# A change to a kernel

A Trainium2 kernel in raw Bass. Each change is traced through the code before it is run; then its result is given, and at the end why.

## The inputs

From the reference program:

~~~python
D_MODEL = 2048
BATCH = 1
SEQ = 256
DEPTH = 1
DEC_BATCH = 8
DEC_SEQ = 1
PAST_LEN = 2048
PAGE_SIZE = 128
HEAD_DIM = 64
N_HEADS_A = 16
N_KV_A = 2
G_A = N_HEADS_A // N_KV_A
N_HEADS_B = 16
D_A = N_HEADS_A * HEAD_DIM
D_B = N_HEADS_B * HEAD_DIM
D_MIX = D_A + D_B
D_IN = D_A + 2 * N_KV_A * HEAD_DIM + 3 * D_B
WINDOW_A = 128
DILATIONS = ((128, 1), (512, 4), (2048, 16))
WINDOW_B_MAX = 2048
ROT_DIM = HEAD_DIM // 4
ROPE_THETA = 500000.0
D_FF = 5632
CONV_W = 3
BLOCK = 128
EPS = 1e-6
NEG = -1e30
kernel_name = 'hymba_swa_sink_dilated_convffn_step'
_drawn_inputs = setup_inputs
def setup_inputs(seed: int = 0) -> dict:
    key = jax.random.key(seed)
    ks = jax.random.split(key, 24)
    def nrm(k, shape, scale):
        return jax.random.normal(k, shape, jnp.float32) * scale
    na = min(WINDOW_A, PAST_LEN)
    nbf = min(WINDOW_B_MAX, PAST_LEN)
    return {
        'x_prompt': nrm(ks[0], (BATCH, SEQ, D_MODEL), 1.0),
        'x_sample': nrm(ks[1], (DEC_BATCH, DEC_SEQ, D_MODEL), 1.0),
        'cache_a_k': nrm(ks[2], (DEPTH, DEC_BATCH, na, N_KV_A, HEAD_DIM), 1.0),
        'cache_a_v': nrm(ks[3], (DEPTH, DEC_BATCH, na, N_KV_A, HEAD_DIM), 1.0),
        'cache_b_k': nrm(ks[4], (DEPTH, DEC_BATCH, nbf, N_HEADS_B, HEAD_DIM), 1.0),
        'cache_b_v': nrm(ks[5], (DEPTH, DEC_BATCH, nbf, N_HEADS_B, HEAD_DIM), 1.0),
        'state_conv': nrm(ks[6], (DEPTH, DEC_BATCH, CONV_W - 1, D_FF), 1.0),
        'w_in': nrm(ks[7], (DEPTH, D_MODEL, D_IN), D_MODEL ** -0.5),
        'w_out': nrm(ks[8], (DEPTH, D_MIX, D_MODEL), D_MIX ** -0.5),
        'attn_sinks': nrm(ks[9], (DEPTH, N_KV_A, G_A), 0.5),
        'g_out_a': 1.0 + nrm(ks[10], (DEPTH, D_A), 0.05),
        'g_out_b': 1.0 + nrm(ks[11], (DEPTH, D_B), 0.05),
        'g_pre_mix': 1.0 + nrm(ks[12], (DEPTH, D_MODEL), 0.05),
        'g_post_mix': 1.0 + nrm(ks[13], (DEPTH, D_MODEL), 0.05),
        'g_pre_ffn': 1.0 + nrm(ks[14], (DEPTH, D_MODEL), 0.05),
        'g_post_ffn': 1.0 + nrm(ks[15], (DEPTH, D_MODEL), 0.05),
        'w_gate': nrm(ks[16], (DEPTH, D_MODEL, D_FF), D_MODEL ** -0.5),
        'w_up': nrm(ks[17], (DEPTH, D_MODEL, D_FF), D_MODEL ** -0.5),
        'conv_w': nrm(ks[18], (DEPTH, CONV_W, D_FF), CONV_W ** -0.5),
        'conv_b': nrm(ks[19], (DEPTH, D_FF), 0.02),
        'w_down': nrm(ks[20], (DEPTH, D_FF, D_MODEL), D_FF ** -0.5),
    }
def setup_inputs(seed=0):
    import zlib
    import numpy as np
    out = dict(_drawn_inputs(seed))
    spreads = {}
    factors = {'attn_sinks': 4.401, 'conv_b': 4.979}
    for name, (base, spread) in spreads.items():
        noise = np.random.default_rng([zlib.crc32(name.encode()), seed]).standard_normal(out[name].shape)
        drawn = base * np.exp(spread * noise) if base else spread * noise
        out[name] = __import__('jax').numpy.asarray(drawn.astype(out[name].dtype))
    for name, factor in factors.items():
        out[name] = (out[name] * factor).astype(out[name].dtype)
    return out
~~~

## The kernel

This version passes the check below. Parts that the changes do not touch are left out, as marked.

~~~python
from contextlib import ExitStack
import numpy as np
import concourse.bass as bass
from concourse import mybir
F32 = mybir.dt.float32
F32R = mybir.dt.float32r
ALU = mybir.AluOpType
ACT = mybir.ActivationFunctionType
AX = mybir.AxisListType
P = 128
D_MODEL, D_FF = 2048, 5632
HD, H_A, KV_A, H_B = 64, 16, 2, 16
SEQ, NDEC, PAST = 256, 8, 2048
TOK = SEQ + NDEC
ROW = 320
ROT, THETA, EPS = 16, 500000.0, 1e-6
SCALE = HD ** -0.5
WINDOW_A = 128
DILATIONS = ((128, 1), (512, 4), (2048, 16))
NEG = 1e30
MT = D_MODEL // P
OT = 8
FT = D_FF // P
CH = 1024
RING = 4
G_IN = 17
G_OUT = D_MODEL // 256
G_FF = D_FF // 256
N_IN, N_OUTA, N_OUTB, N_GU, N_DOWN = G_IN * 4, G_OUT * 2, G_OUT * 2, G_FF * 8, 2 * FT
CHUNKS = N_IN + N_OUTA + N_OUTB + N_GU + N_DOWN
SUMS = MT // 2
OUT_V = 6
STEPS = N_IN + N_OUTA
N_ATT = STEPS
B_OUTB = STEPS
B_GU = B_OUTB + N_OUTB
B_DOWN = B_GU + N_GU
KEYS_B = 320
KB = KEYS_B + 1
KA = WINDOW_A + 1
KSPLIT_B = ((0, 128), (128, 256), (256, KB))
KSPLIT_A = ((0, 65), (65, KA))
C_GPM, C_GQM, C_GPF, C_GQF = 0, 16, 32, 48
C_GOUT = 64
C_SINK = 80
C_SROW = C_SINK + H_A
C_CW = C_SROW + 1
C_CB = C_CW + 3 * FT
C_ST = C_CB + FT
N_PAR = C_ST + FT * 16
T_COS, T_SIN, T_MA, T_MB, T_MD = 0, TOK, 2 * TOK, 2 * TOK + 384, 2 * TOK + 768
N_TAB = T_MD + KB
SWAP = list(range(8, 16)) + list(range(0, 8)) + list(range(16, 32))
def groups_in():
    order = [("kvA", 0, 4)] + [("qA", t, t) for t in range(4)]
    for t in range(4):
        order += [("qB", t, 5 + t), ("kB", t, 9 + t), ("vB", t, 13 + t)]
    return order
GROUPS = groups_in()
GI = {(kind, t): gi for gi, (kind, t, _) in enumerate(GROUPS)}
PAIRS = 16
FIRST = 8
WARM = 13
X_PARTS = ((0, 2), (2, 4), (4, 8), (8, 12), (12, 16))
def part_in(n):
    return (n % 2, n // 2) if n < FIRST else (n // 4, n % 4)
def group_end(gi):
    if gi < 2:
        return FIRST - 1 + gi
    return 4 * (gi + 1) if gi < G_IN else N_IN + 2 * (gi - G_IN + 1)
def make_plan():
    plan = {n: [] for n in range(-1, N_ATT + 1)}
    add = lambda n, *s: plan[n].append(s)
# ... lines 74 to 110 left out
PLAN = make_plan()
MISC = [s for n in sorted(PLAN) for s in PLAN[n]
        if s[0] in ("ss", "ss2", "vtr", "vdx", "vdec", "aS", "aR", "aV", "aO", "bS", "bR", "bV", "bO", "N", "NF")]
def misc(kind, *args):
    return MISC.index((kind,) + args)
class Line:
    def __init__(self, eng, sem):
        self.eng, self.sem, self.n, self.at = eng, sem, 0, 0
    def do(self, ins):
        ins.then_inc(self.sem, 1)
        self.n += 1
        return self.n
    def need(self, n):
        self.eng.wait_ge(self.sem, self.at + n)
    def step(self, ins):
        self.need(self.do(ins))
    def loop(self, i, per):
        self.at, self.start, self.per = i * per, self.n, per
    def end(self, trips):
        assert self.n - self.start == self.per
        self.at = 0
        self.n = self.start + trips * self.per
def build(nc, d):
    ctx = ExitStack()
    with ctx:
        def sem(name):
            return ctx.enter_context(nc.semaphore(name))
        def sb(name, shape, dt=F32, into=ctx):
            return into.enter_context(nc.sbuf_tensor(name, shape, dt))
        xT = sb("xT", [P, MT, TOK])
# ... lines 141 to 144 left out
        ident = sb("ident", [P, P])
        ones = sb("ones", [P, P])
        eps = sb("eps", [P, 1])
        rB = sb("rB", [P, TOK])
        rms = sb("rms", [P, TOK])
# ... lines 150 to 152 left out
        ysq = sb("ysq", [P, MT, ROW])[:, :, 0:TOK]
        with ExitStack() as over:
            hl = sb("hl", [P, MT, ROW], F32R, over)[:, :, 0:TOK]
        yT = sb("yT", [P, MT, ROW])[:, :, 0:TOK]
        with ExitStack() as att:
            def sa(name, shape, dt=F32):
                return sb(name, shape, dt, att)
# ... lines 160 to 181 left out
            PT = sa("PT", [P, 2, 384])
# ... lines 183 to 196 left out
        NU = SEQ + 2 + 3 * NDEC
        with ExitStack() as ffn:
# ... lines 199 to 202 left out
            U = sb("U", [P, 2, NU], F32, ffn)
# ... lines 204 to 209 left out
        def per_head(c):
            return small[:, c:c + 8].rearrange("p (t a b) -> p t a b", t=2, a=2)
# ... lines 212 to 217 left out
        ps = ctx.enter_context(nc.psum_tensor("ps", [P, 8, 512], F32))
        B_S, B_T, B_M = 4, 6, 7
# ... lines 220 to 251 left out
        qsel_ready = sem("qsel_ready")
        norm_a = sem("norm_a")
        squares_ready = sem("squares_ready")
        o_normed, oh_ready, o1_ready, o2_ready = sem("o_normed"), sem("oh_ready"), sem("o1_ready"), sem("o2_ready")
        aq_ready = sem("aq_ready")
        a_min, a_exp, a_p, aV_done = sem("a_min"), sem("a_exp"), sem("a_p"), sem("aV_done")
        b_exp, b_rec = sem("b_exp"), sem("b_rec")
        ysq_ready, ysq_used = sem("ysq_ready"), sem("ysq_used")
        x1_ready, h2h_ready, h2l_ready = sem("x1_ready"), sem("h2h_ready"), sem("h2l_ready")
        sum_ready = sem("sum_ready")
        rB_ready = sem("rB_ready")
        state_ready, u_ready, tap_ready, conv_ready = (sem(n) for n in ("state_ready", "u_ready", "tap_ready", "conv_ready"))
        u_kept = sem("u_kept")
        gelu_ready, up_taken, g_ready, gh_ready, gl_ready = (
            sem(n) for n in ("gelu_ready", "up_taken", "g_ready", "gh_ready", "gl_ready"))
        down_done = sem("down_done")
        down_v = sem("down_v")
        out_ready = [sem(f"out_ready{c}") for c in range(MT // 2)]
        ysq2_ready = sem("ysq2_ready")
        quarters_ready, part_ready, rP_ready = sem("quarters_ready"), sem("part_ready"), sem("rP_ready")
        yg_ready, sqx_ready = sem("yg_ready"), sem("sqx_ready")
        stored, other_stored = sem("stored"), sem("other_stored")
        dve_line, act_line, pool_line = sem("dve_line"), sem("act_line"), sem("pool_line")
        block = ctx.enter_context(nc.Block())
        def chunk(base, i, per, j):
            return i * per + (base + j), (base + j) % RING, i * (per // RING) + (base + j) // RING
        def vn_free(t):
            return 8 + 2 * (t - 2) + 2
        @block.sync
        def _(sp):
            def load(c, src):
                n, slot, _ = c
                if not isinstance(n, int) or n >= RING:
                    sp.wait_ge(lo_ready, n - (RING - 1))
                sp.dma_start(raw[:, slot], src).then_inc(raw_landed[slot], 16)
            def load_x(c):
                k0, k1 = X_PARTS[c]
                sp.dma_start(xT[:, k0:k1], d["x"][:, k0:k1]).then_inc(x_landed[c], 16)
            def load_in(n):
                g, c = part_in(n)
                load(chunk(n, 0, 4, 0), d["w_in"][GROUPS[g][2], c])
            w0 = d["w_in"][GROUPS[0][2], 0]
            load_x(0)
            sp.dma_start(raw[:, 0, 0:CH // 2], w0[:, 0:CH // 2]).then_inc(half_landed, 16)
            load_x(1)
            sp.dma_start(raw[:, 0, CH // 2:CH], w0[:, CH // 2:CH]).then_inc(raw_landed[0], 16)
            load_in(1)
            load_x(2)
            load_in(2)
            load_x(3)
            load_in(3)
            load_x(4)
            load_in(4)
            load_in(5)
            sp.dma_start(tab[:, 0:2 * TOK], d["tab"][:, 0:2 * TOK]).then_inc(angles_landed, 16)
            load_in(6)
            load_in(7)
            sp.dma_start(ident[:], d["ident"]).then_inc(tab_landed, 16)
            sp.dma_start(tab[:, 2 * TOK:], d["tab"][:, 2 * TOK:]).then_inc(tab_landed, 16)
            load_in(8)
            load_in(9)
            sp.dma_start(par[:, C_CW:], d["par"][:, C_CW:]).then_inc(par_landed, 16)
            for n in range(10, N_IN):
                load_in(n)
            with sp.Fori(0, (N_OUTA + N_OUTB) // 4) as i:
                for j in range(4):
                    load(chunk(N_IN, i, 4, j), d["w_out"][i * 4 + j])
            for c in range(4):
                load(chunk(B_GU, 0, 8, 2 * c), d["w_gate"][c])
                load(chunk(B_GU, 0, 8, 2 * c + 1), d["w_up"][c])
            with sp.Fori(0, G_FF - 1) as i:
                for j in range(4):
                    load(chunk(B_GU + 8, i, 8, j), d["w_gate"][i * 4 + (4 + j)])
                for j in range(4):
                    load(chunk(B_GU + 8, i, 8, 4 + j), d["w_up"][i * 4 + (4 + j)])
            with sp.Fori(0, N_DOWN // 4) as i:
                for j in range(4):
                    load(chunk(B_DOWN, i, 4, j), d["w_down"][i * 4 + j])
            for jj in (0, 1, 6, 2, 3, 4, 7, 5):
                sp.wait_ge(out_ready[jj], 1)
                sp.dma_start(d["out_y"][:, 2 * jj:2 * jj + 2], yT[:, 2 * jj:2 * jj + 2]).then_inc(stored, 16)
            sp.wait_ge(stored, 16 * (MT // 2))
        @block.scalar
        def _(act):
            line = Line(act, act_line)
            def split(c):
                n, slot, lap = c
                act.wait_ge(raw_landed[slot], lap * 16 + 16)
                if not isinstance(n, int) or n >= RING:
                    act.wait_ge(weights_used, n - (RING - 1))
                nc.scalar.copy(wh[:, slot], raw[:, slot]).then_inc(hi_ready, 1)
            def free_misc(ins):
                ins.then_inc(misc_free, 1)
            def stage(kind, *a):
                if kind == "ss":
                    act.wait_ge(misc_ready, misc(kind, *a) + 1)
                    free_misc(nc.scalar.copy(rms[:], ps[:, B_M, 0:TOK]))
                elif kind == "ss2":
                    act.wait_ge(misc_ready, misc(kind, *a) + 1)
                    act.wait_ge(const_ready, 1)
                    free_misc(nc.scalar.activation(rms[:], ps[:, B_M, 0:TOK], ACT.Sqrt, bias=eps[:],
                                                   scale=1.0 / (32 * D_MODEL)))
                elif kind == "vtr":
                    T, = a
# ... lines 356 to 358 left out
                    if T == 4:
                        nc.scalar.copy(vnA[:], ps[:, B_M, 0:256].rearrange("p (b c) -> p b c", b=2)).then_inc(misc_free, 1)
                    else:
                        nc.scalar.copy(vn[:, T % 2], ps[:, B_M].rearrange("p (b c) -> p b c", b=2)).then_inc(misc_free, 1)
                elif kind == "vdec":
                    act.wait_ge(misc_ready, misc(kind) + 1)
                    nc.scalar.copy(vdec[:], ps[0:NDEC, B_M, 0:P]).then_inc(misc_free, 1)
                elif kind == "vdx":
                    t, = a
                    act.wait_ge(misc_ready, misc(kind, *a) + 1)
                    if t:
                        act.wait_ge(Vk_full, 16 * 2 * t)
                    nc.scalar.copy(v8[:], ps[0:NDEC, B_M, 0:256]).then_inc(misc_free, 1)
                elif kind == "S":
                    p, = a
                    for h in range(2):
# ... lines 375 to 379 left out
                        nc.scalar.activation(Sm[:, hd % 4, P:384], Sm[:, hd % 4, P:384], ACT.Exp, scale=-1.0,
                                             bias=m[:, 1:2], accum_out=ll[:, p % 2, h, 1:2]).then_inc(exp_ready, 1)
                    if p < 8:
                        act.wait_ge(sinkarg_ready, p + 1)
                        nc.scalar.activation(es[:, p % 2], es[:, p % 2], ACT.Exp).then_inc(sinkexp_ready, 1)
                elif kind == "T":
                    p, h = a
                    act.wait_ge(pt_ready, 2 * p + h + 1)
                    if p:
                        act.wait_ge(pv_ready, p)
                    nc.scalar.copy(PT[:, h], ps[:, B_T, 0:384]).then_inc(pt_copied, 1)
                elif kind == "O":
                    p, = a
# ... lines 393 to 400 left out
                elif kind == "aR":
                    act.wait_ge(misc_ready, misc(kind, *a) + 1)
                    line.do(nc.scalar.copy(aPT[0:65, 0:128], ps[0:65, B_M, 0:128]))
                    nc.scalar.copy(aPT[0:64, 128:256], ps[0:64, B_M, 128:256]).then_inc(misc_free, 1)
                elif kind == "aV":
                    act.wait_ge(misc_ready, misc(kind, *a) + 1)
                    nc.scalar.copy(oR[:], ps[:, B_M, 0:256]).then_inc(misc_free, 1)
                elif kind == "bS":
                    u, = a
                    act.wait_ge(misc_free, misc(kind, *a) + 1)
                    if u:
                        act.wait_ge(misc_ready, misc("bR", u - 1) + 1)
                    nc.scalar.activation(bP[:], bP[:], ACT.Exp, scale=-1.0, bias=bmn, accum_out=bl).then_inc(b_exp, 1)
                elif kind == "bR":
                    act.wait_ge(misc_ready, misc(kind, *a) + 1)
                    line.do(nc.scalar.copy(pT[:, 0:256], ps[:, B_M, 0:256]))
                    nc.scalar.copy(pT[0:65, 256:384], ps[0:65, B_M, 256:384]).then_inc(misc_free, 1)
                elif kind == "bV":
                    u, = a
                    act.wait_ge(misc_ready, misc(kind, *a) + 1)
                    act.wait_ge(b_rec, u + 1)
                    nc.scalar.activation(oR[:], ps[:, B_M, 0:256], ACT.Copy, scale=bri[u % 2]).then_inc(misc_free, 1)
                elif kind == "bO":
                    u, = a
# ... lines 425 to 443 left out
                elif kind == "NF":
                    X, = a
# ... lines 446 to 459 left out
            def high(c):
                act.wait_ge(x_landed[c], 16)
                for j in range(*X_PARTS[c]):
                    nc.scalar.activation(hh[:, j], xT[:, j], ACT.Copy,
                                         scale=par[:, C_GPM + j:C_GPM + j + 1]).then_inc(xh_ready, 1)
            def square_x(q):
                nc.scalar.activation(xsq[:, 4 * q:4 * q + 4], xT[:, 4 * q:4 * q + 4], ACT.Square).then_inc(xsq_act, 1)
            high(0)
            act.wait_ge(half_landed, 16)
            nc.scalar.copy(wh[:, 0, 0:CH // 2], raw[:, 0, 0:CH // 2]).then_inc(half_hi, 1)
            high(1)
            act.wait_ge(raw_landed[0], 16)
            nc.scalar.copy(wh[:, 0, CH // 2:CH], raw[:, 0, CH // 2:CH]).then_inc(hi_ready, 1)
            split(chunk(0, 0, 4, 1))
            high(2)
# ... lines 475 to 489 left out
            with act.Fori(0, G_OUT // 2) as i:
                line.loop(i, 2)
                for g in range(2):
# ... lines 493 to 495 left out
                    act.wait_ge(ysq_used, i * 2 + (g + 1))
                    nc.scalar.activation(sq[:], yT[:, bass.ds(i * 4 + 2 * g, 2)], ACT.Square).then_inc(ysq_ready, 1)
                    act.wait_ge(ysq_ready, i * 2 + (g + 1))
                    for k in range(2):
# ... lines 500 to 505 left out
            line.end(G_OUT // 2)
            act.wait_ge(sum_ready, 1)
            nc.scalar.activation(rms[:], ps[:, B_M, 0:TOK], ACT.Sqrt, bias=eps[:], scale=1.0 / D_MODEL).then_inc(norm_a, 1)
            for jj in range(MT // 2):
                act.wait_ge(x1_ready, jj + 1)
                for j in (2 * jj, 2 * jj + 1):
                    nc.scalar.activation(hh[:, j], xT[:, j], ACT.Copy,
                                         scale=par[:, C_GPF + j:C_GPF + j + 1]).then_inc(h2h_ready, 1)
                nc.scalar.activation(sqx[:, 2 * jj:2 * jj + 2], xT[:, 2 * jj:2 * jj + 2], ACT.Square).then_inc(sqx_ready, 1)
                if jj:
                    split(chunk(B_GU, 0, 8, jj + 2))
            split(chunk(B_GU, 0, 8, 10))
            act.wait_ge(sum_ready, 2)
            nc.scalar.copy(rms[:], ps[:, B_M, 0:TOK]).then_inc(norm_a, 1)
            split(chunk(B_GU, 0, 8, 11))
            act.wait_ge(sum_ready, 3)
            nc.scalar.activation(rms[:], ps[:, 6, 0:TOK], ACT.Sqrt, bias=eps[:],
                                 scale=1.0 / (32 * D_MODEL)).then_inc(norm_a, 1)
            def ffn_gate(i, at):
                for j in {0: (), 1: (6,)}.get(at, (3, 4, 5, 6)):
                    split(chunk(B_GU, i, 8, j))
                act.wait_ge(u_ready, i + 1)
                for k in range(2):
                    nc.scalar.activation(cv[:, k], U[:, k, 0:NU - 2], ACT.Identity,
                                         scale=par[:, bass.ds(i * 2 + (C_CW + k), 1)],
                                         bias=par[:, bass.ds(i * 2 + (C_CB + k), 1)]).then_inc(tap_ready, 1)
                split(chunk(B_GU, i, 8, 12 if at == 0 else 7))
                act.wait_ge(conv_ready, i + 1)
# ... lines 534 to 537 left out
                act.wait_ge(g_ready, i + 1)
                nc.scalar.copy(gh[:, bass.ds(i * 2, 2)], up[:]).then_inc(gh_ready, 1)
            ffn_gate(0, 0)
            ffn_gate(1, 1)
            line.loop(0, 1)
            with act.Fori(0, G_FF - 2) as i:
                line.loop(i, 1)
                ffn_gate(i + 2, 2)
            line.end(G_FF - 2)
            line.step(nc.scalar.activation(sq[:, 0, 0:1], eps[:], ACT.Sqrt))
            for half in range(2):
                with act.Fori(0, FT // 4 - half) as i:
                    for j in range(4):
                        split(chunk(B_DOWN + FT * half, i, 4, j + 3))
                if half == 1:
                    split(chunk(B_DOWN + FT, FT // 4 - 1, 4, 3))
                for m in range(8):
                    if m < 7:
                        act.wait_ge(down_done, 7 * half + m + 1)
                    else:
                        act.wait_ge(weights_used, B_DOWN + FT * (half + 1))
                    nc.scalar.activation(ysq[:, 8 * half + m], ps[:, (m + 4) % 8, 0:TOK], ACT.Square).then_inc(ysq2_ready, 1)
                    if half == 1 and m == 6:
                        act.wait_ge(quarters_ready, 1)
                        nc.scalar.activation(rms[:], ps[:, 4, 0:TOK], ACT.Copy, scale=1.0 / 32).then_inc(part_ready, 1)
            act.wait_ge(sum_ready, 4)
            nc.scalar.activation(rms[:], ps[:, 5, 0:TOK], ACT.Sqrt, bias=eps[:], scale=1.0 / D_MODEL).then_inc(norm_a, 1)
            act.wait_ge(rB_ready, 3)
            act.wait_ge(down_v, MT)
            nc.scalar.copy(ps[:, 6, 0:TOK], rB[:]).then_inc(rP_ready, 1)
        @block.vector
        def _(dve):
            line = Line(dve, dve_line)
            V = nc.vector
            def split(c):
                n, slot, _ = c
                dve.wait_ge(hi_ready, n + 1)
                V.tensor_tensor(wl[:, slot], raw[:, slot], wh[:, slot].bitcast(F32), ALU.subtract).then_inc(lo_ready, 1)
            def wide(x, n=2):
                return x.unsqueeze(1).to_broadcast([x.shape[0], n, x.shape[1]])
            def rotate(dst, src, n, scale):
                cos, sin = wide(tab[:, T_COS:T_COS + TOK], n), wide(tab[:, T_SIN:T_SIN + TOK], n)
                line.do(V.scalar_tensor_tensor(r1[:, 0:n], src, scale, cos, ALU.mult, ALU.mult))
                line.do(V.stream_shuffle(sh[:, 0:n], src, SWAP))
                if n == 1:
                    V.tensor_tensor(vT[:, 0], ps[:, 1, 0:TOK], rB[:], ALU.mult).then_inc(kv_taken, 1)
                line.need(line.n)
                line.step(V.scalar_tensor_tensor(sh[:, 0:n], sh[:, 0:n], scale, sin, ALU.mult, ALU.mult))
                return V.tensor_tensor(dst, r1[:, 0:n], sh[:, 0:n], ALU.add)
            def evac(gi):
                dve.wait_ge(weights_used, group_end(gi))
                b = 2 * (gi % 2)
                src = ps[:, b:b + 2, 0:TOK]
                if gi >= G_IN:
                    g = gi - G_IN
                    V.tensor_copy(yT[:, 2 * g:2 * g + 2], src).then_inc(evac_done, 1)
                    return
                kind, t, _ = GROUPS[gi]
# ... lines 596 to 625 left out
                else:
                    dve.wait_ge(v_stored, 16 * (t + 1))
                    dve.wait_ge(misc_ready, (misc("vdx", t - 1) if t else misc("vdec")) + 1)
                    V.tensor_tensor(vT[:], src, wide(rB[:]), ALU.mult).then_inc(evac_done, 1)
            def stage(kind, *a):
                if kind == "evac":
# ... lines 632 to 662 left out
                elif kind == "R":
# ... lines 664 to 669 left out
                    for h in range(2):
                        x = Sm[:, (2 * p + h) % 4]
                        line.do(V.tensor_scalar(x[:, 0:P], x[:, 0:P], rl[:, p % 2, h, 0:1], None, ALU.mult))
                        V.tensor_scalar(x[:, P:384], x[:, P:384], rl[:, p % 2, h, 1:2], None,
                                        ALU.mult).then_inc(scaled_ready, 1)
                elif kind == "aS":
                    dve.wait_ge(misc_ready, misc(kind, *a) + 1)
# ... lines 677 to 723 left out
            def low_x(c):
                for j in range(*X_PARTS[c]):
                    dve.wait_ge(xh_ready, j + 1)
                    V.scalar_tensor_tensor(hl[:, j], xT[:, j], par[:, C_GPM + j:C_GPM + j + 1],
                                           hh[:, j].bitcast(F32), ALU.mult, ALU.subtract).then_inc(xl_ready, 1)
# ... lines 729 to 738 left out
            def square_x(q):
                x4 = xT[:, 4 * q:4 * q + 4]
                V.tensor_tensor(xsq[:, 4 * q:4 * q + 4], x4, x4, ALU.mult).then_inc(xsq_dve, 1)
            for n in range(N_ATT):
                split(chunk(0, 0, 4, n + 2))
# ... lines 744 to 755 left out
            with dve.Fori(0, G_OUT // 2) as i:
                for g in range(2):
# ... lines 758 to 761 left out
                    y2 = yT[:, bass.ds(i * 4 + 2 * g, 2)]
                    V.tensor_tensor(y2, ps[:, b:b + 2, 0:TOK], y2, ALU.add).then_inc(evac_done, 1)
            dve.wait_ge(norm_a, 1)
            V.reciprocal(rB[:], rms[:]).then_inc(rB_ready, 1)
            dve.wait_ge(rB_ready, 1)
            def low(jj):
                for j in (2 * jj, 2 * jj + 1):
                    dve.wait_ge(h2h_ready, j + 1)
                    V.scalar_tensor_tensor(hl[:, j], xT[:, j], par[:, C_GPF + j:C_GPF + j + 1],
                                           hh[:, j].bitcast(F32), ALU.mult, ALU.subtract).then_inc(h2l_ready, 1)
            dve.wait_ge(yg_ready, G_OUT)
            for jj in range(MT // 2):
                y2, x2 = yT[:, 2 * jj:2 * jj + 2], xT[:, 2 * jj:2 * jj + 2]
                line.step(V.tensor_tensor(y2, y2, wide(rB[:]), ALU.mult))
                V.tensor_tensor(x2, x2, y2, ALU.add).then_inc(x1_ready, 1)
                if jj:
                    low(jj - 1)
# ... lines 779 to 781 left out
            for j in (8, 9, 10):
                split(chunk(B_GU, 0, 8, j))
            dve.wait_ge(norm_a, 3)
            V.reciprocal(rB[:], rms[:]).then_inc(rB_ready, 1)
            dve.wait_ge(rB_ready, 2)
            def ffn(i, at):
                for j in {0: (), 1: (5,)}.get(at, (2, 3, 4, 5)):
# ... lines 789 to 792 left out
                line.do(V.tensor_tensor(U[:, :, 2:2 + SEQ], ps[:, g:g + 2, 0:SEQ], wide(rB[:, 0:SEQ]), ALU.mult))
                V.tensor_tensor(U_dec[:, :, :, 2], ps[:, g:g + 2, SEQ:TOK], wide(rB[:, SEQ:TOK]), ALU.mult).then_inc(u_ready, 1)
                if at == 0:
                    dve.wait_ge(weights_used, B_GU + 8)
                    V.tensor_tensor(up[:], ps[:, 2:4, 0:TOK], wide(rB[:]), ALU.mult).then_inc(up_taken, 1)
                split(chunk(B_GU, i, 8, 11 if at == 0 else 6))
                dve.wait_ge(tap_ready, i * 2 + 2)
# ... lines 800 to 812 left out
                else:
                    for j in (7, 8, 9):
                        split(chunk(B_GU, i, 8, j))
                    dve.wait_ge(weights_used, i * 8 + (B_GU + 8))
                    V.tensor_tensor(up[:], ps[:, 2:4, 0:TOK], wide(rB[:]), ALU.mult).then_inc(up_taken, 1)
                dve.wait_ge(up_taken, i + 1)
                dve.wait_ge(gelu_ready, i + 1)
                V.tensor_tensor(up[:], up[:], ge[:], ALU.mult).then_inc(g_ready, 1)
                dve.wait_ge(g_ready, i + 1)
                dve.wait_ge(gh_ready, i + 1)
                V.tensor_tensor(gl[:, bass.ds(i * 2, 2)], up[:], gh[:, bass.ds(i * 2, 2)].bitcast(F32),
                                ALU.subtract).then_inc(gl_ready, 1)
            ffn(0, 0)
            ffn(1, 1)
            with dve.Fori(0, G_FF - 2) as i:
                line.loop(i, 4)
                ffn(i + 2, 2)
            line.end(G_FF - 2)
            for half in range(2):
                with dve.Fori(0, FT // 4 - half) as i:
                    for j in range(4):
                        split(chunk(B_DOWN + FT * half, i, 4, j + 2))
                if half == 1:
                    for j in range(2):
                        split(chunk(B_DOWN + FT, FT // 4 - 1, 4, j + 2))
                for m in range(8):
                    dve.wait_ge(ysq2_ready, 8 * half + m + 1)
                    j = 8 * half + m
                    V.tensor_scalar(yT[:, j], ps[:, (m + 4) % 8, 0:TOK], par[:, C_GQF + j:C_GQF + j + 1], None,
                                    ALU.mult).then_inc(down_v, 1)
            dve.wait_ge(norm_a, 4)
            V.reciprocal(rB[:], rms[:]).then_inc(rB_ready, 1)
            dve.wait_ge(rB_ready, 3)
            dve.wait_ge(down_v, MT)
            for jj in range(OUT_V):
                y2, x2 = yT[:, 2 * jj:2 * jj + 2], xT[:, 2 * jj:2 * jj + 2]
                t2 = ps[:, 2 * (jj % 2):2 * (jj % 2) + 2, 0:TOK]
                if jj == 1:
                    dve.wait_ge(rP_ready, 1)
                line.step(V.tensor_tensor(t2, y2, wide(ps[:, 6, 0:TOK] if jj else rB[:]), ALU.mult))
                V.tensor_tensor(y2, t2, x2, ALU.add).then_inc(out_ready[jj], 1)
        @block.gpsimd
        def _(pool):
            line = Line(pool, pool_line)
            G = nc.gpsimd
            def stage(kind, *a):
                if kind == "evac":
                    gi, = a
                    if gi >= G_IN:
                        return
                    what, t, _ = GROUPS[gi]
                    if what == "kvA":
                        pool.wait_ge(evac_done, gi + 1)
                        G.dma_start(d["out_ka"], kA[:]).then_inc(other_stored, 16)
                        G.dma_start(d["out_va"], vT[:, 0]).then_inc(v_stored, 16)
                    elif what == "kB":
                        pool.wait_ge(evac_done, gi + 1)
                        G.dma_start(d["out_kb"][t], ks[:, t % 2]).then_inc(kv_stored[t % 2], 16)
                    elif what == "vB":
                        pool.wait_ge(evac_done, gi + 1)
                        G.dma_start(d["out_vb"][t], vT[:]).then_inc(v_stored, 16)
                elif kind == "qsel":
# ... lines 875 to 919 left out
            def load_K(u):
                G.dma_start(Kt[:], d["kb"][u]).then_inc(Kt_landed, 16)
            def load_V(u):
                G.dma_start(Vk[:, 0:2], d["vb"][u, :, 0:2]).then_inc(Vk_landed, 16)
                G.dma_start(Vk[0:64, 2], d["vb"][u, 0:64, 2]).then_inc(Vk_landed, 16)
            def load_vself(u):
                v = u % 2
                G.dma_start(Vk[64:65, 2], v8[:, P * v:P * v + P]).then_inc(Vk_full, 16)
# ... lines 928 to 933 left out
            def clear_squares():
                G.memset(sqa[:], 0.0).then_inc(ysq_used, 1)
            pool.wait_ge(misc_free, len(MISC))
            pool.wait_ge(par_landed, 16)
            clear_squares()
            with pool.Fori(0, G_OUT - 1) as i:
                pool.wait_ge(ysq_ready, i + 1)
                pool.wait_ge(ysq_used, i + 1)
                G.tensor_tensor(sqa[:], sqa[:], sq[:], ALU.add).then_inc(ysq_used, 1)
            pool.wait_ge(sum_ready, 1)
            line.step(G.memset(U[:], 0.0))
            def window(i):
                if not isinstance(i, int) or i > 0:
                    pool.wait_ge(conv_ready, i)
                    pool.wait_ge(u_kept, i)
                G.tensor_copy(U_dec[:, :, :, 0:2],
                              par[:, bass.ds(i * (32) + C_ST, 32)].rearrange("p (k s c) -> p k s c", k=2, c=2)
                              ).then_inc(state_ready, 1)
                pool.wait_ge(u_ready, i + 1)
                line.do(G.tensor_copy(co[:, bass.ds(i * 2, 2), 0:2], U[:, :, SEQ:SEQ + 2]))
                G.tensor_copy(co[:, bass.ds(i * 2, 2), 2:2 + 2 * NDEC].rearrange("p k (s c) -> p k s c", c=2),
                              U_dec[:, :, :, 1:3]).then_inc(u_kept, 1)
            window(0)
            with pool.Fori(0, G_FF - 1) as i:
                line.loop(i, 1)
                window(i + 1)
            line.end(G_FF - 1)
            pool.wait_ge(u_kept, G_FF)
            G.dma_start(d["out_conv"], co[:]).then_inc(other_stored, 16)
            pool.wait_ge(gl_ready, G_FF)
            clear_squares()
            for k in range(MT // 4):
                pool.wait_ge(ysq2_ready, 2 * k + 2)
                pool.wait_ge(ysq_used, SUMS + 1 + k)
                G.tensor_tensor(sqa[:], sqa[:], ysq[:, 2 * k:2 * k + 2], ALU.add).then_inc(ysq_used, 1)
            pool.wait_ge(rP_ready, 1)
            for jj in range(OUT_V, MT // 2):
                y2, x2 = yT[:, 2 * jj:2 * jj + 2], xT[:, 2 * jj:2 * jj + 2]
                line.step(G.tensor_tensor(y2, y2, rB[:].unsqueeze(1).to_broadcast([P, 2, TOK]), ALU.mult))
                G.tensor_tensor(y2, y2, x2, ALU.add).then_inc(out_ready[jj], 1)
            pool.wait_ge(other_stored, 32)
            pool.wait_ge(kv_stored[0], 32)
            pool.wait_ge(kv_stored[1], 32)
            pool.wait_ge(v_stored, 16 * 5)
        @block.tensor
        def _(pe):
            def mm3(out, w, x, xl, start, stop):
                slot, c = w
                a, b = wh[:, slot, c:c + P], wl[:, slot, c:c + P]
                nc.tensor.matmul(out, a, x, start=start, stop=False)
                nc.tensor.matmul(out, a, xl, start=False, stop=False)
                return nc.tensor.matmul(out, b, x, start=False, stop=stop)
            def gemm(c, bank, xh, xl, kt0, first, last, split=None, inside=None):
                n, slot, _ = c
                if isinstance(n, int) and n == 0:
                    pe.wait_ge(half_lo, 1)
                else:
# ... lines 991 to 1003 left out
            def quarter_sums(src, q):
                for j in range(4):
                    ins = nc.tensor.matmul(ps[32 * j:32 * j + 32, B_M, 0:TOK], ones[:, 0:32], src[:, 4 * q + j],
                                           start=q == 0, stop=q == 3)
                return ins
            def take_misc(kind, *a):
                n = misc(kind, *a)
                if n:
                    pe.wait_ge(misc_free, n)
            def stage(kind, *a):
# ... lines 1014 to 1019 left out
                elif kind == "ss2":
                    take_misc(kind, *a)
                    nc.tensor.matmul(ps[:, B_M, 0:TOK], ones[:], rms[:], start=True, stop=True).then_inc(misc_ready, 1)
                elif kind == "vdx":
                    t, = a
# ... lines 1025 to 1029 left out
                elif kind == "vtr":
                    T, = a
# ... lines 1032 to 1039 left out
                elif kind == "vdec":
                    take_misc(kind, *a)
                    nc.tensor.transpose(ps[0:NDEC, B_M, 0:P], vT[:, 0, SEQ:TOK], ident[:]).then_inc(misc_ready, 1)
                elif kind == "S":
                    p, = a
# ... lines 1045 to 1056 left out
                    for h, (q, k) in enumerate(qk):
                        nc.tensor.matmul(ps[:, B_S + h, P:384], q[:, P:SEQ], k[:, 0:SEQ], start=True,
                                         stop=True).then_inc(scores_ready, 1)
                elif kind == "T":
                    p, h = a
# ... lines 1062 to 1075 left out
                    def v(b, h):
                        c = HD * (t // 2) if p < 8 else P * m + HD * h
                        return vnA[:, b, c:c + HD] if p < 8 else vn[:, t % 2, b, c:c + HD]
                    def out(b, h):
                        return ps[HD * h:HD * h + HD, B_S + b, 384:512]
# ... lines 1081 to 1162 left out
            def sum_squares():
                pe.wait_ge(ysq_used, SUMS)
                for k in range(2):
                    nc.tensor.matmul(ps[:, B_M, 0:TOK], ones[:], sqa[:, k], start=k == 0, stop=False)
                pe.wait_ge(ysq_ready, SUMS)
                for k in range(2):
                    ins = nc.tensor.matmul(ps[:, B_M, 0:TOK], ones[:], sq[:, k], start=False, stop=k == 1)
                ins.then_inc(sum_ready, 1)
            pe.wait_ge(const_ready, 2)
            for k in range(WARM):
# ... lines 1173 to 1193 left out
            for s in PLAN[N_ATT]:
                stage(*s)
            pe.wait_ge(misc_free, len(MISC))
            with pe.Fori(0, G_OUT // 2) as i:
                for g in range(2):
# ... lines 1199 to 1209 left out
            pe.wait_ge(sqx_ready, 8)
            quarter_sums(sqx, 3).then_inc(sum_ready, 1)
            def ffn(i, bank):
                if bank == 0:
                    pe.wait_ge(u_ready, i)
                for c in range(4):
                    gemm(chunk(B_GU, i, 8, c), bank, hh, hl, 4 * c, c == 0, c == 3)
                    if bank and c == 0:
                        pe.wait_ge(norm_a, 2)
                        nc.tensor.matmul(ps[:, 6, 0:TOK], ones[:], rms[:], start=True, stop=True).then_inc(sum_ready, 1)
                pe.wait_ge(up_taken, i)
                for c in range(4):
                    gemm(chunk(B_GU, i, 8, 4 + c), 2, hh, hl, 4 * c, c == 0, c == 3)
# ... lines 1223 to 1225 left out
            def down(c, kt, first, last, half):
                n, slot, _ = c
                pe.wait_ge(lo_ready, n + 1)
                for m in range(8):
# ... lines 1230 to 1233 left out
                    if first and half == 1:
                        pe.wait_ge(down_v, m + 1)
                    ins = mm3(ps[:, (m + 4) % 8, 0:TOK], (slot, P * m), gh[:, kt], gl[:, kt], first, last)
                    if last and m < 7:
# ... lines 1238 to 1255 left out
            pe.wait_ge(lo_ready, ends[1][0] + 1)
            for m in range(8):
                for j, (n, slot, _) in enumerate(ends):
                    kt = FT - 2 + j
                    ins = mm3(ps[:, (m + 4) % 8, 0:TOK], (slot, P * m), gh[:, kt], gl[:, kt], False, j == 1)
                    if m == 7:
                        ins.then_inc(weights_used, 1)
                if m < 7:
                    ins.then_inc(down_done, 1)
                if m == 4:
                    pe.wait_ge(ysq_used, SUMS + 1 + MT // 4)
                    pe.wait_ge(down_v, MT // 2 + 1)
                    pe.wait_ge(ysq2_ready, MT // 2 + 2)
                    for k, x in enumerate((sqa[:, 0], sqa[:, 1], ysq[:, 8], ysq[:, 9])):
                        nc.tensor.matmul(ps[32 * k:32 * k + 32, 4, 0:TOK], ones[:, 0:32], x, start=True, stop=False)
                if m == 6:
                    pe.wait_ge(ysq2_ready, MT - 2)
                    for k in range(4):
                        ins = nc.tensor.matmul(ps[32 * k:32 * k + 32, 4, 0:TOK], ones[:, 0:32], ysq[:, 10 + k],
                                               start=False, stop=True)
                    ins.then_inc(quarters_ready, 1)
            pe.wait_ge(down_v, MT // 2 + 2)
            pe.wait_ge(ysq2_ready, MT - 1)
            nc.tensor.matmul(ps[:, 5, 0:TOK], ones[:], ysq[:, MT - 2], start=True, stop=False)
            pe.wait_ge(part_ready, 1)
            nc.tensor.matmul(ps[:, 5, 0:TOK], ones[:], rms[:], start=False, stop=False)
            pe.wait_ge(ysq2_ready, MT)
            nc.tensor.matmul(ps[:, 5, 0:TOK], ones[:], ysq[:, MT - 1], start=False, stop=True).then_inc(sum_ready, 1)
def shape_tables():
    tab = np.zeros((P, N_TAB), np.float32)
    q = np.arange(P)[:, None]
    def count(dist):
        return sum(((dist >= 0) & (dist <= w) & (dist % s == 0)).astype(int) for w, s in DILATIONS)
    def cost(c):
        return np.where(c > 0, -np.log(np.maximum(c, 1)), NEG).astype(np.float32)
    dist = np.concatenate([q - np.arange(P)[None], P + q - np.arange(2 * P)[None]], axis=1)
    tab[:, T_MA:T_MA + 384] = cost(((dist >= 0) & (dist <= WINDOW_A)).astype(int))
    tab[:, T_MB:T_MB + 384] = cost(count(dist))
    tab[:, T_MD:T_MD + KB] = cost(count(np.concatenate([rows_b_dist(), [0]])))[None]
    half = ROT // 2
    inv = np.float32(THETA) ** (-np.arange(half, dtype=np.float32) * np.float32(2.0 / ROT))
    pos = np.concatenate([np.arange(SEQ), np.full(NDEC, PAST)]).astype(np.float32)
    ang = (pos[:, None] * inv[None]).astype(np.float32).astype(np.float64)
    cos, sin = np.cos(ang).T.astype(np.float32), np.sin(ang).T.astype(np.float32)
    for o in (0, HD):
        tab[o:o + HD, T_COS:T_COS + TOK] = 1.0
        tab[o:o + half, T_COS:T_COS + TOK] = cos
        tab[o + half:o + ROT, T_COS:T_COS + TOK] = cos
        tab[o:o + half, T_SIN:T_SIN + TOK] = -sin
        tab[o + half:o + ROT, T_SIN:T_SIN + TOK] = sin
    return tab
def rows_b_dist():
    dist = set()
    for w, s in DILATIONS:
        dist |= set(range(s, w + 1, s))
    return np.array(sorted(dist, reverse=True))
def kernel(**inputs):
# ... lines 1313 to 1316 left out
    def cols(a, n):
        return np.reshape(a, (n, P)).T
# ... lines 1319 to 1326 left out
    arrays["par"] = asc(np.concatenate([
        cols(v["g_pre_mix"][0], MT), cols(v["g_post_mix"][0], MT), cols(v["g_pre_ffn"][0], MT),
        cols(v["g_post_ffn"][0], MT), cols(v["g_out_a"][0], OT), cols(v["g_out_b"][0], OT),
        np.broadcast_to(sinks, (P, H_A)), np.tile(sinks, NDEC)[:, None],
# ... lines 1331 to 1356 left out
    d = {n: nc.dram_tensor("in_" + n, a.shape, F32, kind="ExternalInput").ap() for n, a in arrays.items()}
    d.update({n: nc.dram_tensor(n, s, F32, kind="ExternalOutput").ap() for n, s in outs.items()})
# ... lines 1359 to 1375 left out
~~~

## The check

Each version is built for the chip and then run in the instruction-level simulator with its race detector on. The run must end, and the outputs must be finite and agree with the reference within bounds. A version can fail by a data race, a semaphore race, a deadlock, NaN or inf, wrong values, a read of memory that it has not written, or a refusal by the build. The simulator fills memory that was never written with NaN and refuses most reads of bytes that still belong to an earlier tile.

## Change 1, to the kernel above

~~~diff
--- before.py
+++ after.py
@@ -30,6 +30,8 @@
 CHUNKS = N_IN + N_OUTA + N_OUTB + N_GU + N_DOWN
 SUMS = MT // 2
 OUT_V = 6
+QT = TOK // 4
+ADD_PE = ((0, 7), (1, 0), (2, 1), (3, 2), (4, 3), (5, 7))
 STEPS = N_IN + N_OUTA
 N_ATT = STEPS
 B_OUTB = STEPS
@@ -270,6 +272,7 @@
         ysq2_ready = sem("ysq2_ready")
         quarters_ready, part_ready, rP_ready = sem("quarters_ready"), sem("part_ready"), sem("rP_ready")
         yg_ready, sqx_ready = sem("yg_ready"), sem("sqx_ready")
+        rS_ready, zr_ready, pe_out = (sem(n) for n in ("rS_ready", "zr_ready", "pe_out"))
         stored, other_stored = sem("stored"), sem("other_stored")
         dve_line, act_line, pool_line = sem("dve_line"), sem("act_line"), sem("pool_line")
         block = ctx.enter_context(nc.Block())
@@ -327,8 +330,8 @@
             with sp.Fori(0, N_DOWN // 4) as i:
                 for j in range(4):
                     load(chunk(B_DOWN, i, 4, j), d["w_down"][i * 4 + j])
-            for jj in (0, 1, 6, 2, 3, 4, 7, 5):
-                sp.wait_ge(out_ready[jj], 1)
+            for jj in (0, 1, 6, 3, 2, 4, 7, 5):
+                sp.wait_ge(out_ready[jj], 2 if 2 * jj < len(ADD_PE) else 1)
                 sp.dma_start(d["out_y"][:, 2 * jj:2 * jj + 2], yT[:, 2 * jj:2 * jj + 2]).then_inc(stored, 16)
             sp.wait_ge(stored, 16 * (MT // 2))
         @block.scalar
@@ -561,10 +564,12 @@
                         act.wait_ge(quarters_ready, 1)
                         nc.scalar.activation(rms[:], ps[:, 4, 0:TOK], ACT.Copy, scale=1.0 / 32).then_inc(part_ready, 1)
             act.wait_ge(sum_ready, 4)
-            nc.scalar.activation(rms[:], ps[:, 5, 0:TOK], ACT.Sqrt, bias=eps[:], scale=1.0 / D_MODEL).then_inc(norm_a, 1)
-            act.wait_ge(rB_ready, 3)
-            act.wait_ge(down_v, MT)
-            nc.scalar.copy(ps[:, 6, 0:TOK], rB[:]).then_inc(rP_ready, 1)
+            nc.scalar.activation(rms[:, 0:QT], ps[:, 5, 0:QT], ACT.Sqrt, bias=eps[:], scale=1.0 / D_MODEL).then_inc(norm_a, 1)
+            act.wait_ge(rP_ready, 1)
+            nc.scalar.copy(rB[:], ps[:, 6, 0:TOK]).then_inc(rS_ready, 1)
+            for n, (j, bank) in enumerate(ADD_PE):
+                act.wait_ge(pe_out, n + 1)
+                nc.scalar.copy(yT[:, j], ps[:, bank, 0:TOK]).then_inc(out_ready[j // 2], 1)
         @block.vector
         def _(dve):
             line = Line(dve, dve_line)
@@ -841,15 +846,16 @@
                     V.tensor_scalar(yT[:, j], ps[:, (m + 4) % 8, 0:TOK], par[:, C_GQF + j:C_GQF + j + 1], None,
                                     ALU.mult).then_inc(down_v, 1)
             dve.wait_ge(norm_a, 4)
-            V.reciprocal(rB[:], rms[:]).then_inc(rB_ready, 1)
-            dve.wait_ge(rB_ready, 3)
+            V.reciprocal(rms[:, P:P + QT], rms[:, 0:QT]).then_inc(rB_ready, 1)
             dve.wait_ge(down_v, MT)
-            for jj in range(OUT_V):
-                y2, x2 = yT[:, 2 * jj:2 * jj + 2], xT[:, 2 * jj:2 * jj + 2]
-                t2 = ps[:, 2 * (jj % 2):2 * (jj % 2) + 2, 0:TOK]
-                if jj == 1:
-                    dve.wait_ge(rP_ready, 1)
-                line.step(V.tensor_tensor(t2, y2, wide(ps[:, 6, 0:TOK] if jj else rB[:]), ALU.mult))
+            dve.wait_ge(rP_ready, 1)
+            inv = ps[:, 6, 0:TOK]
+            for j0, j1 in ((0, 1), (1, 2), (2, 4), (4, 6)):
+                yz = yT[:, j0:j1]
+                V.tensor_tensor(yz, yz, wide(inv, j1 - j0), ALU.mult).then_inc(zr_ready, j1 - j0)
+            for jj in range(len(ADD_PE) // 2, OUT_V):
+                y2, x2, t2 = yT[:, 2 * jj:2 * jj + 2], xT[:, 2 * jj:2 * jj + 2], ps[:, 4:6, 0:TOK]
+                line.step(V.tensor_tensor(t2, y2, wide(inv), ALU.mult))
                 V.tensor_tensor(y2, t2, x2, ALU.add).then_inc(out_ready[jj], 1)
         @block.gpsimd
         def _(pool):
@@ -966,7 +972,7 @@
                 pool.wait_ge(ysq2_ready, 2 * k + 2)
                 pool.wait_ge(ysq_used, SUMS + 1 + k)
                 G.tensor_tensor(sqa[:], sqa[:], ysq[:, 2 * k:2 * k + 2], ALU.add).then_inc(ysq_used, 1)
-            pool.wait_ge(rP_ready, 1)
+            pool.wait_ge(rS_ready, 1)
             for jj in range(OUT_V, MT // 2):
                 y2, x2 = yT[:, 2 * jj:2 * jj + 2], xT[:, 2 * jj:2 * jj + 2]
                 line.step(G.tensor_tensor(y2, y2, rB[:].unsqueeze(1).to_broadcast([P, 2, TOK]), ALU.mult))
@@ -1274,13 +1280,42 @@
                         ins = nc.tensor.matmul(ps[32 * k:32 * k + 32, 4, 0:TOK], ones[:, 0:32], ysq[:, 10 + k],
                                                start=False, stop=True)
                     ins.then_inc(quarters_ready, 1)
+            def sum_by_token_quarters(x, start, stop):
+                for q in range(4):
+                    ins = nc.tensor.matmul(ps[32 * q:32 * q + 32, 5, 0:QT], ones[:, 0:32], x[:, QT * q:QT * q + QT],
+                                           start=start, stop=stop)
+                return ins
             pe.wait_ge(down_v, MT // 2 + 2)
             pe.wait_ge(ysq2_ready, MT - 1)
-            nc.tensor.matmul(ps[:, 5, 0:TOK], ones[:], ysq[:, MT - 2], start=True, stop=False)
+            sum_by_token_quarters(ysq[:, MT - 2], True, False)
             pe.wait_ge(part_ready, 1)
-            nc.tensor.matmul(ps[:, 5, 0:TOK], ones[:], rms[:], start=False, stop=False)
+            sum_by_token_quarters(rms, False, False)
             pe.wait_ge(ysq2_ready, MT)
-            nc.tensor.matmul(ps[:, 5, 0:TOK], ones[:], ysq[:, MT - 1], start=False, stop=True).then_inc(sum_ready, 1)
+            sum_by_token_quarters(ysq[:, MT - 1], False, True).then_inc(sum_ready, 1)
+            def add_x(n):
+                j, bank = ADD_PE[n]
+                nc.tensor.matmul(ps[:, bank, 0:TOK], ident[:], xT[:, j], start=True, stop=False)
+            def add_y(n):
+                j, bank = ADD_PE[n]
+                pe.wait_ge(zr_ready, j + 1)
+                nc.tensor.matmul(ps[:, bank, 0:TOK], ident[:], yT[:, j], start=False, stop=True).then_inc(pe_out, 1)
+            pe.wait_ge(down_v, MT - 3)
+            add_x(0)
+            add_x(1)
+            pe.wait_ge(rB_ready, 3)
+            for q in range(4):
+                ins = nc.tensor.matmul(ps[:, 6, QT * q:QT * q + QT], ones[32 * q:32 * q + 1, :],
+                                       rms[32 * q:32 * q + 1, P:P + QT], start=True, stop=True)
+            ins.then_inc(rP_ready, 1)
+            pe.wait_ge(down_v, MT)
+            for n in range(3):
+                add_x(n + 2)
+                add_y(n)
+            add_y(3)
+            pe.wait_ge(out_ready[0], 1)
+            add_x(5)
+            add_y(4)
+            add_y(5)
 def shape_tables():
     tab = np.zeros((P, N_TAB), np.float32)
     q = np.arange(P)[:, None]
~~~

### Trace

1. Hunks in order.
 - Constants: `QT = 66`, and `ADD_PE` pairs yT column j with bank: 0→7, 1→0, 2→1, 3→2, 4→3, 5→7.
 - Three semaphores are added: `rS_ready`, `zr_ready`, `pe_out`.
 - Sync: store order is 0,1,6,3,2,4,7,5, and the wait is 2 for jj 0..2, else 1.
 - Scalar: Sqrt into `rms[:, 0:66]` from bank 5; `rB` copied from bank 6; six copies from `ADD_PE` banks to `yT`.
 - Vector: reciprocal to `rms[:, 128:194]`; in-place scaling of yT 0..5; jj 3..5 through banks 4 and 5.
 - GpSimd: waits `rS_ready` instead of `rP_ready`.
 - Tensor: bank 5 sums by token quarters; a broadcast into bank 6; x and y added with `ident` matmuls.

2. Bank 5 sums. Do the four outputs clear each other? `ps[32 * q:32 * q + 32, 5, 0:QT]` places each in its own quadrant, and the Trainium skill's PSUM page gives the zero region as bank × quadrants written. Each quadrant sees start once (ysq 14), then rms, then ysq 15. With K = 128 and 32 stationary columns, quadrant q holds the sums for tokens 66q..66q+65, and 4·66 = 264 = TOK. The quarter data in `rms` carries the factor 1/32 as before, and all 128 partitions are summed, so the total is unchanged. Bank 5 had its last reads at m = 1, and `down_v >= MT // 2 + 2` = 10 covers both, because each down_v follows its ysq2_ready.

3. `rms` reuse. The PE reads the whole of `rms` before `sum_ready` 4. Scalar then writes columns 0:66 and raises `norm_a` to 4; Vector waits for that and writes 128:194, disjoint from 0:66. The PE waits `rB_ready` 3: earlier reciprocals gave 1 and 2, so only this one reaches 3. Columns 66:128 are never read afterwards.

4. Broadcast. `ones[32q:32q+1, :]` against `rms[32q:32q+1, P:P+QT]` has K = 1 at start partitions 0, 32, 64, 96, all legal. Each output is 128 × 66 at columns 66q, ending at 264. Every start clears bank 6's bits but not its data, and nothing accumulates there. The values are 1/rms on all partitions. Bank 6 was last read at m = 2; `down_v >= 13` exceeds 11.

5. Can those four matmuls collide? They sit in different row tiles and write one bank. The skill's PSUM page reports that such overlapping writes can raise a collision on silicon. Their bytes are disjoint and they come from one queue. Whether the simulator models row-tile concurrency is not shown by these lines, so this stays a possible fault.

6. Bank 6 readers. After `rP_ready` 1, Scalar runs `copy(rB[:], ps[:, 6, 0:TOK])` while Vector reads `inv`, also bank 6, and no wait stands between them. By bytes this is two reads and no conflict. By the skill, reads by two engines of one bank × quadrant at once collide on silicon too. The old code ordered its bank 6 write before Vector's reads. This is a second possible bank conflict, dependent on whether the detector counts read against read.

7. `rB` rewrite. Its earlier readers are Vector's ffn products, all finished before the down phase's results, which feed this chain. GpSimd reads `rB` only after `rS_ready`, raised by the copy. Its yT columns 12..15 were written before `down_v` 16: `rS_ready` follows `rP_ready`, but the PE raises that after `down_v` 13 only. Is column 15 covered? Vector issues the reciprocal after the m loop, which had to wait `ysq2_ready` 16, and the PE waits for that reciprocal's completion. The vector page shows a later read may see stale data without a wait, but here the reciprocal starts after `norm_a` 4 and its completion follows that of the m = 7 multiply in a strict FIFO. GpSimd touches columns 14 and 15 only after its first steps. It closes by completion order of Vector.

8. Vector scaling. It waits `down_v` MT and `rP_ready`. Only `inv` is in PSUM, so one PSUM input. The increments 1,1,2,2 give zr totals 1,2,4,6. The PE needs j+1: 1,2,3,4,5,6; thresholds 3 and 5 are met by jumps to 4 and 6, when both columns are done. The skill's overview lists compute increments as 1. Does the step of 2 break the build? No printed line settles that; it is a small risk.

9. x adds. `add_x(0)` on bank 7 needs m = 3 (down_v 12); `add_x(1)` on bank 0 needs 13. `down_v >= 13` is waited. Banks 1, 2, 3 follow `down_v` 16. The PE reads `xT`, which nobody writes now, and `ident`, already used for transposes. Each bank holds one open group.

10. Middle and last trips. n = 0: x into bank 1, then y into bank 7, pe_out 1. n = 1: x into bank 2, y into bank 0. n = 2: x into bank 3, y into bank 1. Then y into bank 2, pe_out 4. Reuse of bank 7 waits `out_ready[0] >= 1`, whose first increment is Scalar's copy of n = 0; the second comes later from the same FIFO. `add_x(5)`, `add_y(4)`, `add_y(5)` bring pe_out to 6. The chain has no cycle.

11. Scalar writes `yT[:, j]` after `pe_out` n+1, when the PE has read that column and Vector has scaled it. Each of out_ready 0..2 receives two increments, matching the sync wait; jj 3..5 get one from Vector, 6 and 7 one from GpSimd.

12. Vector's jj 3..5 use `ps[:, 4:6]` each time. Banks 4 and 5 were last read by Scalar before `norm_a` 4. Between multiply and add `line.step` waits. The next multiply overwrites t2 behind the add's read with no wait; the skill says the next op does not start until the pipe empties, so the read is over. The write-then-read direction is the one waited on.

13. Values: y/rms·g plus x, by identity matmul in F32, keeps fp32 products; NaN has no source, since every read column is written.

14. Weighing. No count, lifetime or value fails. The riskiest new access is the unordered pair of bank 6 reads by Scalar and Vector, with the row-tile writes beside it; as byte accesses, both are conflict-free, and `rP_ready` closes the write before both reads. The forecast is a pass, with a bank conflict as the chief alternative.

Verdict before the run: it passes the check (chance of passing: 66 in 100).

### Result

The version failed with a data race.

~~~text
PsumBankConflict: PSUM bank conflict (core 0): PE WRITE(ps) and the earlier PE WRITE(ps) both use PSUM bank 6, partitions 0-31, and nothing orders them: the earlier instruction is PE instruction #9437 and engine PE is only synchronized with PE instructions through #9434. PSUM collision: two Tensor Engine matmuls from different row tiles (stationary operands at SBUF partitions 0 and 32, tiling mode 32x128) write the same PSUM bank quadrant (partitions 0-127 and 0-127) without ordering. The PE array runs different row tiles of one tiling mode concurrently; on trn2 this is NRT error 1004 (PSUM_COLLISION) at 4 or more fp32 columns per matmul and silently wrong sums at 1-2 columns.
Prior Instruction I-7661 :  PE Matmult wait:S[rB_ready]>=3 out=[dt.float32@ps_set+3072:[[4096, 128], [1, 66]]] in=[dt.float32@rms_set+128:[[264, 1], [1, 66]], dt.float32@ones_set:[[128, 1], [1, 128]]] start_tensor_calc=True stop_tensor_calc=True tile_size=(32, 128) tile_position=(0, 0) 
Current Instruction I-7662 :  PE Matmult out=[dt.float32@ps_set+3138:[[4096, 128], [1, 66]]] in=[dt.float32@rms_set+8576:[[264, 1], [1, 66]], dt.float32@ones_set+4096:[[128, 1], [1, 128]]] start_tensor_calc=True stop_tensor_calc=True tile_size=(32, 128) tile_position=(32, 0) 
~~~

## Trying a fix

Step 5 found it: I-7661 and I-7662 are the q = 0 and q = 1 broadcasts, row tiles 0 and 32, both writing bank 6 unordered. Each broadcast needs a completion wait on its predecessor. Step 6's unordered bank 6 reads need ordering too.

~~~diff
--- before.py
+++ after.py
@@ -566,5 +566,5 @@
             act.wait_ge(sum_ready, 4)
             nc.scalar.activation(rms[:, 0:QT], ps[:, 5, 0:QT], ACT.Sqrt, bias=eps[:], scale=1.0 / D_MODEL).then_inc(norm_a, 1)
-            act.wait_ge(rP_ready, 1)
+            act.wait_ge(rP_ready, 4)
             nc.scalar.copy(rB[:], ps[:, 6, 0:TOK]).then_inc(rS_ready, 1)
             for n, (j, bank) in enumerate(ADD_PE):
@@ -849,5 +849,5 @@
             V.reciprocal(rms[:, P:P + QT], rms[:, 0:QT]).then_inc(rB_ready, 1)
             dve.wait_ge(down_v, MT)
-            dve.wait_ge(rP_ready, 1)
+            dve.wait_ge(rS_ready, 1)
             inv = ps[:, 6, 0:TOK]
             for j0, j1 in ((0, 1), (1, 2), (2, 4), (4, 6)):
@@ -1305,7 +1305,8 @@
             pe.wait_ge(rB_ready, 3)
             for q in range(4):
-                ins = nc.tensor.matmul(ps[:, 6, QT * q:QT * q + QT], ones[32 * q:32 * q + 1, :],
-                                       rms[32 * q:32 * q + 1, P:P + QT], start=True, stop=True)
-            ins.then_inc(rP_ready, 1)
+                if q:
+                    pe.wait_ge(rP_ready, q)
+                nc.tensor.matmul(ps[:, 6, QT * q:QT * q + QT], ones[32 * q:32 * q + 1, :],
+                                 rms[32 * q:32 * q + 1, P:P + QT], start=True, stop=True).then_inc(rP_ready, 1)
             pe.wait_ge(down_v, MT)
             for n in range(3):
~~~

Each later broadcast starts only after the previous one has completed, so no two row tiles write bank 6 together. Scalar needs all four increments, and Vector reads bank 6 only after Scalar's copy has finished, through rS_ready. Neither new wait closes a cycle: Scalar's copy does not depend on Vector's scaling. The remaining risk is a fault that the first message hid, such as the increment of 2 on zr_ready or the rewritten banks 4 and 5. A pass is likely. Chance of passing: 86 in 100.

The patched version failed with a data race.

~~~text
RaceCondition: Single-core race (core 0)
WRITE(ps) without proper synchronization with prior op READ(ps) which is DVE instruction #1033, but this WRITE is only synchronized with DVE instructions through #1032.
Prior Instruction I-2741 : DVE TensorTensor wait:S[dve_line]>=261 out=[dt.float32@yT_set+1920:[[5120, 128], [320, 2], [1, 264]]] in=[dt.float32@ps_set+2048:[[4096, 128], [512, 2], [1, 264]], dt.float32@xT_set+1584:[[4224, 128], [1, 528]]] op=AluOpType.add  update:S[out_ready3]++1
Current Instruction I-2742 : DVE TensorTensor out=[dt.float32@ps_set+2048:[[4096, 128], [512, 2], [1, 264]]] in=[dt.float32@yT_set+2560:[[5120, 128], [320, 2], [1, 264]], dt.float32@ps_set+3072:[[4096, 128], [0, 2], [1, 264]]] op=AluOpType.mult  update:S[dve_line]++1
~~~

### A second try, on top of the first

The bank 6 conflict is gone; a fault it hid now shows. I-2741 is the jj = 3 add: DVE instruction #1033 reads `ps[:, 4:6]` and raises `out_ready3`. I-2742 is the jj = 4 multiply, which overwrites the same banks while synchronized only through #1032, the jj = 3 multiply that `line.step` awaited. The change set this off by giving every jj one `t2 = ps[:, 4:6, 0:TOK]`; the old code alternated two bank pairs, so the next step's wait came before reuse. Step 8 of the trace covered the first try's increments, but step 12 wrongly took this reuse as closed. The add must complete before reuse, for jj = 4 and again for jj = 5. The other banks carry the Tensor engine's sums and `inv`, so a wait on `out_ready[jj]`, which the add already raises, is the smallest cure.

~~~diff
--- before.py
+++ after.py
@@ -858,4 +858,5 @@
                 line.step(V.tensor_tensor(t2, y2, wide(inv), ALU.mult))
                 V.tensor_tensor(y2, t2, x2, ALU.add).then_inc(out_ready[jj], 1)
+                dve.wait_ge(out_ready[jj], 1)
         @block.gpsimd
         def _(pool):
~~~

The add of jj 3, 4 or 5 is the only instruction that raises its `out_ready[jj]`, so a count of 1 proves that the read of banks 4 and 5 is over before the next multiply writes them. The wait after jj 5 is satisfied by its own add. No new semaphore or cycle appears, and the sync engine's wait for the same count is untouched. The remaining risk is another hidden ordering fault in the concurrent tail of Tensor and Scalar work. Chance of passing: 90 in 100.

The patched version passed the check.

The runs confirm that both reported races are gone and the counts are right; the patched version was not run on a chip. The patch cures them. No run tested the `rS_ready` wait alone. The patch gives up overlap between Scalar's copy and Vector's scaling, and between broadcasts; the wait after jj 5 guards nothing. Step 8 weighed `zr_ready`'s increment of 2, not "the first try's increments".

## Why change 1 failed

The deciding rule is in the Trainium skill's PSUM page: row tiles of one tiling mode must not write one bank × quadrant unordered, and disjoint columns do not help. Before the change, the final sums used the whole array (`ones[:]`, K = 128), and Scalar's copy filled bank 6, so no row tiles met there.

The second fault has its own rule. An instruction that overwrites bytes must be ordered after the earlier read of them, on Vector as well; the checker takes no order for such a pair from Vector's program order alone. `line.step` orders the multiply before the add, not the add before the next multiply. Before the change, `2 * (jj % 2)` alternated the banks, and each intermediate `line.step` came before the reuse.

A chip would be harmed by the first fault: the skill reports error 1004 at 4 or more fp32 columns, and each of those matmuls has 66. Harm from the second is not shown by these runs.

The trace in hindsight. Step 5 reached the exact pair and let it go: "Their bytes are disjoint and they come from one queue", then "a possible fault". The PSUM page already settled it. The four adjacent matmuls carry only one wait, ahead of the first, so the conflict depends on no schedule. Step 4 called the same operands "all legal" without asking about the bank, and step 14 called the writes "conflict-free" as byte accesses, which is not the bank rule. Step 14's "No count, lifetime or value fails" was false as well: the second race is a fault in the lifetime of `t2`.

Step 6's suspicion was real by the PSUM page: Scalar and Vector could both read bank 6 after `rP_ready`. Whether the checker would report it was not run. The patched version lacks it, since Vector waits for `rS_ready`, which Scalar's copy raises.

Step 12 leaned on the pipe flush for reuse of banks 4 and 5: "so the read is over". The second run refused exactly that. The vector page says that an instruction that is not held can start earlier, so the closure was too strong.

To carry over. When a change adds matmuls of one tiling mode whose stationary operands start at different multiples of 32 partitions, compare output banks and quadrants: same bank × quadrant with no ordering between them is a collision, whatever the columns and although all issue from one queue. When a change replaces alternating buffers by one, look for a wait between the last read and the next write, even within one engine.
